# A change to a kernel

A Trainium2 kernel in raw Bass. Each change is traced through the code before it is run; then its result is given, and at the end why.

## The inputs

From the reference program:

~~~python
D_MODEL = 1024
BATCH = 1
SEQ = 256
DEPTH = 2
DEC_BATCH = 8
DEC_SEQ = 4
PAST_LEN = 1024
PAGE_SIZE = 128
C_CONV = 512
CONV_W = 31
N_HEADS = 8
N_KV = 2
HG = N_HEADS // N_KV
HEAD_DIM = 64
CMP_LEN = 32
CMP_STRIDE = 16
CMP_HID = 64
SLC_BLK = 64
N_SEL = 16
WINDOW = 512
ROPE_THETA = 10000.0
WIN_QBLK = 128
SLC_QBLK = 64
D_FF = ((-(-8 * D_MODEL // 3) + 255) // 256) * 256
ALPHA = (2.0 * DEPTH) ** 0.25
BETA = (8.0 * DEPTH) ** -0.25
LN_EPS = 1e-5
MASK_VALUE = -1e30
FORCE_SCORE = 1e4
KV_W = N_KV * HEAD_DIM
SPLIT_SIZES = (C_CONV, C_CONV, N_HEADS * HEAD_DIM, KV_W, KV_W, KV_W, KV_W, KV_W, KV_W, 3 * N_HEADS, D_MODEL, D_MODEL)
D_IN = sum(SPLIT_SIZES)
SCALE = HEAD_DIM ** -0.5
kernel_name = 'hybrid_conformer_nsa_decode_step'
~~~

The reference program's inputs, by name, type and shape:

~~~text
x_prompt: float32 [1, 256, 1024]
x_sample: float32 [8, 4, 1024]
cache_cmp_k: float32 [2, 80, 128, 2, 64]
cache_cmp_v: float32 [2, 80, 128, 2, 64]
cache_slc_k: float32 [2, 80, 128, 2, 64]
cache_slc_v: float32 [2, 80, 128, 2, 64]
state_win_k: float32 [2, 8, 512, 2, 64]
state_win_v: float32 [2, 8, 512, 2, 64]
state_conv: float32 [2, 8, 30, 512]
page_table: int32 [8, 8]
w_in: float32 [2, 1024, 4376]
cmp_pe_k: float32 [2, 32, 64]
cmp_w1_k: float32 [2, 32, 64, 64]
cmp_w2_k: float32 [2, 64, 64]
cmp_pe_v: float32 [2, 32, 64]
cmp_w1_v: float32 [2, 32, 64, 64]
cmp_w2_v: float32 [2, 64, 64]
conv_w: float32 [2, 31, 512]
conv_b: float32 [2, 512]
conv_ln_g: float32 [2, 512]
conv_ln_b: float32 [2, 512]
w_conv_out: float32 [2, 512, 1024]
w_attn_out: float32 [2, 512, 1024]
w_o: float32 [2, 1024, 1024]
ln1_g: float32 [2, 1024]
ln1_b: float32 [2, 1024]
w_gate: float32 [2, 1024, 2816]
w_up: float32 [2, 1024, 2816]
w_down: float32 [2, 2816, 1024]
ln2_g: float32 [2, 1024]
ln2_b: float32 [2, 1024]
~~~

## The kernel

This version passes the check below. Parts that the changes do not touch are left out, as marked.

~~~python
from contextlib import ExitStack
import numpy as np
import concourse.bass as bass
from concourse import mybir
F32 = mybir.dt.float32
F32R = mybir.dt.float32r
I32 = mybir.dt.int32
ALU = mybir.AluOpType
ACT = mybir.ActivationFunctionType
AX = mybir.AxisListType.X
P = 128
DEPTH, D_MODEL, SEQ, DEC_B, DEC_T = 2, 1024, 256, 8, 4
TOK = SEQ + DEC_B * DEC_T
NEW = DEC_B * DEC_T
PAST, PAGE, POOL = 1024, 128, 80
C_CONV, CONV_W = 512, 31
N_HEADS, N_KV, HD = 8, 2, 64
HG = N_HEADS // N_KV
CMP_LEN, STRIDE, SLC_BLK, WINDOW = 32, 16, 64, 512
D_FF = 2816
ALPHA = (2.0 * DEPTH) ** 0.25
EPS = 1e-5
SCALE = HD ** -0.5
MASKED = -1e30
GELU_C = 0.7978845608028654
KD = D_MODEL // P
KC = C_CONV // P
KF = D_FF // P
NCMP_P = (SEQ - CMP_LEN) // STRIDE + 1
NCMP_S = (PAST + DEC_T - CMP_LEN) // STRIDE + 1
PAGES = PAST // PAGE
HALF = SEQ // P
TAIL = CONV_W - 1
CH_IN = 8 + 6 + 4 + 16
CH_MIX = KD
CH_WO = KD
CH_GU = 2 * KF
CH_DOWN = KF
CHUNKS = CH_IN + CH_MIX + CH_WO + CH_GU + CH_DOWN
O_MIX = CH_IN
O_WO = O_MIX + 2 * KD
O_GU = O_WO + KD
O_DOWN = O_GU + 2 * KF
OUTS = O_DOWN + KD
SLOTS = 3
PAIRS = 3
AHEAD = SLOTS + PAIRS
EARLY = 18
FIRST_GU = CH_IN + CH_MIX + CH_WO
LEAD = EARLY + PAIRS
PG_SLOTS = 3
SMALL = {}
_at = 0
for _n, _w in [("conv_w", KC * CONV_W), ("conv_b", KC), ("cg", KC), ("cb", KC), ("g1", KD), ("b1", KD), ("g2", KD),
               ("b2", KD), ("nsa", KD * 24), ("pek", 16), ("pev", 16)]:
    SMALL[_n] = slice(_at, _at + _w)
    _at += _w
N_SMALL = _at
CONST = {}
_at = 0
for _n, _w in [("ident", P), ("turn", P), ("mean_d", P), ("mean_c", P), ("group", P), ("cos", TOK), ("sin", TOK),
               ("causal", 2 * P), ("cmp_mask", HALF * 16), ("seen", HALF), ("new_mask", 2 * NEW), ("win_mask", 4),
               ("head", 8), ("spread", 2 * P), ("own_kv", 2), ("block", 14), ("masked", 14)]:
    CONST[_n] = slice(_at, _at + _w)
    _at += _w
N_CONST = _at
JOBS = [("g", 0)] + [("u", n) for n in range(4)] + [("g", 1)] + [("u", n) for n in range(4, 8)]
FILLS = {("g", 0): (2, 2, 1), ("g", 1): (1, 1, 1), ("u", 6): (0, 0, 1), ("u", 7): (0, 0, 1)}
C_WIN, C_NW, C_CMP, C_NS, C_SLC, C_END = 0, 512, 544, 608, 640, 1664
def make_constants():
    c = np.zeros((P, N_CONST), np.float32)
    r = np.arange(P)
    c[:, CONST["ident"]] = np.eye(P)
    turn = np.zeros((P, P))
    for m in range(P):
        turn[m + 32 if m % 64 < 32 else m - 32, m] = -1.0 if m % 64 < 32 else 1.0
    c[:, CONST["turn"]] = turn
    c[:, CONST["mean_d"]] = 1.0 / D_MODEL
    c[:, CONST["mean_c"]] = 1.0 / C_CONV
    c[:, CONST["group"]] = (r[:, None] // 16 == r[None, :] // 16)[:, :]
    c[:, CONST["group"]] = (r[:, None] // 16 == r[None, :] // 16) & (r[:, None] % 4 == r[None, :] % 4)
    pos = np.concatenate([np.arange(SEQ), np.tile(PAST + np.arange(DEC_T), DEC_B)]).astype(np.float32)
    inv = np.float32(10000.0) ** (-np.arange(HD // 2, dtype=np.float32) / np.float32(HD // 2))
    ang = (pos[None, :] * inv[r % 32][:, None]).astype(np.float32)
    c[:, CONST["cos"]] = np.cos(ang)
    c[:, CONST["sin"]] = np.sin(ang)
    c[:, CONST["causal"]][:, P:] = np.where(r[None, :] <= r[:, None], 0.0, MASKED)
    ends = np.arange(16) * STRIDE + CMP_LEN - 1
    for t in range(HALF):
        ok = (ends[None, :] <= (t * P + r)[:, None]) & (np.arange(16) < NCMP_P)[None, :]
        c[:, CONST["cmp_mask"]][:, t * 16:t * 16 + 16] = np.where(ok, 0.0, MASKED)
        c[:, CONST["seen"]][:, t] = ok.any(1)
    for gr in range(2):
        seq, step = gr * 4 + r // 32, r % 4
        k = np.arange(NEW)
        ok = (k[None, :] // 4 == seq[:, None]) & (k[None, :] % 4 <= step[:, None])
        c[:, CONST["new_mask"]][:, gr * NEW:(gr + 1) * NEW] = np.where(ok, 0.0, MASKED)
# ... lines 98 to 106 left out
def decoder_kernel(nc, xT, consts, page_table, weights, small, w1, w2, cmp_pages, slc_pages, win, past_u,
                   yT, kv_out, p_conv_out, s_conv_out, win_out):
    with ExitStack() as ctx:
        def tile(name, *free):
            return ctx.enter_context(nc.sbuf_tensor(name, [P] + list(free), F32))
        class Signal:
            def __init__(self, name, per_layer, unit=1, ahead=True):
                self.ahead = ahead
                self.sem, self.per_layer, self.unit, self.name = ctx.enter_context(nc.semaphore(name)), per_layer, unit, name
                self.count = 0
            def __call__(self, layer, k):
                assert (-self.per_layer if self.ahead else 0) < k <= self.per_layer, (self.name, k)
                return self.sem, layer * (self.per_layer * self.unit) + (self.per_layer * self.ahead + k) * self.unit
            def up(self, instruction):
                self.count += 1
                instruction.then_inc(self.sem, self.unit)
                return self.count
            def begin(self, eng):
                eng.sem_inc(self.sem, self.per_layer * self.unit)
            def end(self):
                assert self.count == self.per_layer, (self.name, self.count, self.per_layer)
        x_hi = ctx.enter_context(nc.sbuf_tensor("x_hi", [P, KD, TOK], F32R))
        x_lo = ctx.enter_context(nc.sbuf_tensor("x_lo", [P, KD, TOK], F32R))
# ... lines 130 to 146 left out
        nsa_hi = ctx.enter_context(nc.sbuf_tensor("nsa_hi", [P, KD, 24], F32R))
        nsa_lo = ctx.enter_context(nc.sbuf_tensor("nsa_lo", [P, KD, 24], F32R))
# ... lines 149 to 158 left out
        KCR, VCR, VSL, VWI, KSL, KWI = range(6)
# ... lines 160 to 187 left out
        w_hi = ctx.enter_context(nc.sbuf_tensor("w_hi", [P, PAIRS, 8, P], F32R))
        w_lo = ctx.enter_context(nc.sbuf_tensor("w_lo", [P, PAIRS, 8, P], F32R))
# ... lines 190 to 193 left out
        table = ctx.enter_context(nc.sbuf_tensor("table", [1, DEC_B * PAGES], I32))
        bank = [ctx.enter_context(nc.psum_tensor("proj%d" % i, [P, 512], F32)) for i in range(2)]
        ps_s = ctx.enter_context(nc.psum_tensor("ps_s", [P, 2, 512], F32))
        ps_w = ctx.enter_context(nc.psum_tensor("ps_w", [P, 512], F32))
        ps_t = ctx.enter_context(nc.psum_tensor("ps_t", [P, 2, 512], F32))
        ps_o = ctx.enter_context(nc.psum_tensor("ps_o", [P, 512], F32))
        ps_m = ps_t[:, 0, :]
        ps_g = ps_t[:, 1, :]
        turn_ps = [ps_s[:, 0, :], ps_s[:, 1, :], ps_g] * 2
        stat_ps = [a[:, 0:TOK] for a in (ps_g, ps_m, ps_s[:, 0], ps_s[:, 1], ps_s[:, 0], ps_s[:, 1])]
        def k(name):
            return cst[:, CONST[name]]
        def s(name):
            return sm[:, SMALL[name]]
# ... lines 208 to 211 left out
        def slot_loads(slot, total_, slots):
            return len(range(slot, total_, slots))
# ... lines 214 to 230 left out
        w2_done = Signal("w2_done", 5)
# ... lines 232 to 240 left out
        upv_done = Signal("upv_done", 8)
        out_read = [Signal("out_read%d" % i, OUTS // 2) for i in range(2)]
        ACT_ORDER, DVE_ORDER, POOL_ORDER = 256, 512, 64
        act_order = Signal("act_order", ACT_ORDER)
# ... lines 245 to 303 left out
        x_in = ctx.enter_context(nc.semaphore("x_in"))
        first_hi = ctx.enter_context(nc.semaphore("first_hi"))
        first_lo = ctx.enter_context(nc.semaphore("first_lo"))
        const_in = ctx.enter_context(nc.semaphore("const_in"))
        table_in = ctx.enter_context(nc.semaphore("table_in"))
        zeroed = ctx.enter_context(nc.semaphore("zeroed"))
        carrier_pe = ctx.enter_context(nc.semaphore("carrier_pe"))
        carrier_sp = ctx.enter_context(nc.semaphore("carrier_sp"))
        y_stored = ctx.enter_context(nc.semaphore("y_stored"))
# ... lines 313 to 326 left out
        def before(i, total_, slots):
            if i >= slots:
                return i - slots, 0
            return max(range(i, total_, slots)), 1
        def last_use(j):
            n = j - (CHUNKS - CH_DOWN)
            if n < 0 or (8 * n + 8) % KF == 0:
                return out_done, last_out(j) + 1
            return down_used, n + 1 - sum((8 * m + 8) % KF == 0 for m in range(n))
        def page_user(i):
            return (h_done, i + 1) if i < 4 else (gpv_done, (i - 4) // 2 + 1)
        def layers(eng):
            return eng.Fori(0, DEPTH)
        block = ctx.enter_context(nc.Block())
        @block.sync
        def _(sp):
# ... lines 343 to 347 left out
            def wait_alone(sem, value):
                sp.wait_ge(sem, value)
                sp.sem_inc(carrier_sp, 1)
            def load_chunk(layer, j, source=None):
                slot = j % SLOTS
                user, back = before(j, CHUNKS, SLOTS)
                sp.wait_ge(*lo_ready(layer, user + 1 - back * CHUNKS))
                chunk_in[slot].up(sp.dma_start(wch[:, slot], weights[bass.ds(layer if source is None else source, 1), j].rearrange(
                    "a p (k n) -> p (a k) n", k=8)))
            def load_pages(layer, i, first=0, n=2 * PAGES):
# ... lines 358 to 363 left out
                def load_page(j):
                    page = sp.value_load(table[0:1, bass.ds((i % 4) * 2 * PAGES + j, 1)], min_val=0, max_val=POOL - 1)
                    sp.dma_start(pg[:, slot, bass.ds(j, 1)], source[bass.ds(layer, 1), bass.ds(page, 1)].rearrange(
                        "a b p n -> p (a b) n")).then_inc(pages_in[slot].sem, 16)
# ... lines 368 to 374 left out
            def load_window(layer, gr):
                wait_alone(*gpv_done(layer, gr))
                wait_alone(*win_stored(layer, gr))
                win_in.up(sp.dma_start(wn[:], win[bass.ds(layer, 1), 4 * gr:4 * gr + 4].rearrange("a b p n -> p (a b) n")))
            def load_past(layer):
                wait_alone(*conv_s_ready(layer, 0))
                wait_alone(*conv_stored(layer, 0))
                past_in.up(sp.dma_start(u_s[:], past_u[bass.ds(layer, 1)].rearrange("a p c b t -> p (a c) b t")))
# ... lines 383 to 405 left out
            def body(layer, more):
                for j in range(LEAD, CHUNKS):
# ... lines 408 to 422 left out
                    if more and n == 2 * PAGES:
                        load_window(layer + 1, 0)
                        load_past(layer + 1)
            lead(0, True)
            with sp.Fori(0, DEPTH - 1) as layer:
                body(layer, True)
                lead(layer + 1, False)
            body(DEPTH - 1, False)
# ... lines 431 to 439 left out
        def _(pool):
# ... lines 441 to 451 left out
            def low_part(layer, n):
                pool.wait_ge(*hi_ready(layer, n + 1))
                raw = wch[:, n % SLOTS].rearrange("p k n -> p (k n)")
                hi = w_hi[:, n % PAIRS].rearrange("p k n -> p (k n)")
                lo = w_lo[:, n % PAIRS].rearrange("p k n -> p (k n)")
                for part in range(4):
                    cols = slice(2 * part * P, 2 * (part + 1) * P)
                    last = nc.gpsimd.tensor_tensor(lo[:, cols], raw[:, cols], hi[:, cols].bitcast(F32), ALU.subtract)
                lo_ready.up(last)
# ... lines 461 to 463 left out
            with layers(pool) as layer:
                for n in range(PAIRS, EARLY + PAIRS):
                    low_part(layer, n)
                pool.wait_ge(*out_read[1](layer, KC))
                pool.wait_ge(*small_in(layer, 3))
                out = conv[:, :, SEQ:TOK].rearrange("p c (b t) -> p c b t", b=DEC_B)
                def tap_weight(w):
                    return w.unsqueeze(2).unsqueeze(3).broadcast_to([P, KC, DEC_B, DEC_T])
                def do(i):
                    pool.wait_ge(*pool_order(layer, pool_order.up(i)))
# ... lines 474 to 488 left out
        def _(pe):
# ... lines 490 to 493 left out
            pe.wait_ge(first_lo, KD)
            state = {"out": 0}
            def start_out(layer, o):
                assert o == state["out"]
                state["out"] += 1
                pe.wait_ge(*out_read[o % 2](layer, o // 2))
                return bank[o % 2][:, 0:TOK]
            def project_x(layer, o, j, first):
                ps = start_out(layer, o)
                pe.wait_ge(*lo_ready(layer, j + 1))
                hi, lo = w_hi[:, j % PAIRS], w_lo[:, j % PAIRS]
                for kb in range(KD):
                    if first is not None:
                        pe.wait_ge(*x_lo_ready(layer, first + kb + 1))
                    mm(ps, hi[:, kb], x_hi[:, kb], start=kb == 0, stop=False)
                    mm(ps, lo[:, kb], x_hi[:, kb], start=False, stop=False)
                    last = mm(ps, hi[:, kb], x_lo[:, kb], start=False, stop=kb == KD - 1)
                out_done.up(last)
            def down(layer, n):
                ps = start_out(layer, O_DOWN + n)
                for kb in range(KF):
                    if n == 0:
# ... lines 516 to 520 left out
                    hi, lo = w_hi[:, j % PAIRS, blk % 8], w_lo[:, j % PAIRS, blk % 8]
                    mm(ps, hi, hid_hi[:, kb], start=kb == 0, stop=False)
                    mm(ps, lo, hid_hi[:, kb], start=False, stop=False)
                    last = mm(ps, hi, hid_lo[:, kb], start=False, stop=kb == KF - 1)
                    if blk % 8 == 7 and kb < KF - 1:
                        down_used.up(last)
                out_done.up(last)
            def branch_out(layer, n):
                src_hi, src_lo = (conv_hi, conv_lo) if n < KD else (attn_hi, attn_lo)
                ps = start_out(layer, O_MIX + n)
                j = CH_IN + n // 2
                pe.wait_ge(*lo_ready(layer, j + 1))
                for kb in range(4):
                    if n == KD and kb in (0, 3):
                        pe.wait_ge(*attn_lo_ready(layer, 1 + kb // 3))
                    hi, lo = w_hi[:, j % PAIRS, 4 * (n % 2) + kb], w_lo[:, j % PAIRS, 4 * (n % 2) + kb]
                    mm(ps, hi, src_hi[:, kb], start=kb == 0, stop=False)
                    mm(ps, lo, src_hi[:, kb], start=False, stop=False)
                    last = mm(ps, hi, src_lo[:, kb], start=False, stop=kb == 3)
                out_done.up(last)
            def fill(layer):
                o = state["out"]
                if o < CH_IN:
                    project_x(layer, o, o, None)
                else:
                    if o == O_MIX:
                        pe.wait_ge(*conv_lo_ready(layer, 1))
                    branch_out(layer, o - O_MIX)
            def statistics(layer, n, source, mean, ready):
                ps = stat_ps[stat_done.count]
                for kb in range(n):
                    ready(kb)
                    last = mm(ps, mean, source[:, kb], start=kb == 0, stop=kb == n - 1)
                stat_done.up(last)
            def compress(layer, i):
                if i == 4:
                    pe.wait_ge(*xc_ready(layer, 1))
                    pe.wait_ge(*hs_ready(layer, 4))
                    for c in range(2):
                        for sp_ in range(8):
                            last = mm(ps_w[:, 32 * c:32 * c + 32], w1_sb[:, c, sp_], xc[:, c, sp_], start=sp_ == 0, stop=sp_ == 7)
                else:
                    slot = i % PG_SLOTS
                    pe.wait_ge(*pages_in[slot](layer, i // PG_SLOTS + 1))
                    if i < 2:
                        pe.wait_ge(*upt_ready(layer, 0))
                        pe.wait_ge(*us_read(layer, 0))
                    else:
                        pe.wait_ge(*hs_ready(layer, i - 1))
                    ps = (ps_t[:, 0], ps_w)[i % 2]
                    for c in range(2):
                        for sp_ in range(8):
                            moving = pg[:, slot, :, c * P + sp_ * 16:c * P + sp_ * 16 + 16]
                            last = mm(ps[:, 256 * c:256 * c + 256], w1_sb[:, c, sp_], moving, start=sp_ == 0, stop=sp_ == 7)
                h_done.up(last)
            def second(layer, i):
                pe.wait_ge(*hg_ready(layer, i + 1))
                pe.wait_ge(*cmp_ready(layer, i))
                g = hg[0:64, i % 2]
                pe.wait_ge(*gates_read(layer, 1))
                pe.sem_inc(carrier_pe, 1)
                if i == 4:
                    hk = g[:, 0].rearrange("e g b n -> e (g b n)")
                    hv = g[:, 1].rearrange("e g b n -> e (g b n)")
                    for gg in range(2):
                        mm(ps_o[64 * gg:64 * gg + 64, 0:16], w2_sb[0:64, 0], hk[:, 16 * gg:16 * gg + 16], start=True, stop=True)
                    last = mm(ps_o[0:32, 64:128], hv[:, 0:32], w2_sb[0:64, 1], start=True, stop=True)
                else:
                    for gg in range(2):
                        mm(ps_o[64 * gg:64 * gg + 64, 0:P], w2_sb[0:64, 0], g[:, 0, gg], start=True, stop=True)
                    for b in range(2):
                        for gg in range(2):
                            last = mm(ps_o[0:64, P + (2 * b + gg) * 64:P + (2 * b + gg) * 64 + 64], g[:, 1, gg, b],
                                      w2_sb[0:64, 1], start=True, stop=True)
                w2_done.up(last)
            def unit_scores(layer, u):
                c, t = divmod(u, HALF)
                n = P * (t + 1)
                if u % 4:
                    pe.wait_ge(*us_read(layer, u))
                else:
                    pe.wait_ge(*gpt_act(layer, u // 4 + 1))
                    pe.wait_ge(*gpt_dve(layer, u // 4 + 1))
                for g in range(2):
                    rows = slice(64 * g, 64 * g + 64)
                    toks = slice(t * P, t * P + P)
                    mm(ps_s[:, g, 0:n], q_rot[rows, c, toks], kv[rows, KSL, 0:n], start=True, stop=True)
                    mm(ps_s[:, g, 256:256 + n], q_rot[rows, c, toks], kv[rows, KWI, 0:n], start=True, stop=True)
                us_done.up(mm(ps_w[:, 0:32], q_raw[:, c, toks], kp_cmp[:, 0:32], start=True, stop=True))
            def unit_probs(u):
                base = (u % 2) * 1056
                return res[:, base:base + 1024].rearrange("p (a n) -> p a n", a=4), res[:, base + 1024:base + 1056]
            def unit_transpose(layer, u):
                t = u % HALF
                pr, pc = unit_probs(u)
                pe.wait_ge(*up_ready(layer, u + 1))
                if u % 4:
                    pe.wait_ge(*uo_ready(layer, u))
                else:
                    pe.wait_ge(*go_ready(layer, u // 4 + 1))
                for a in range(4):
                    for kt in range(t + 1):
                        at = (2 * a + kt) * P
                        pe.transpose(ps_t[:, at // 512, at % 512:at % 512 + P], pr[:, a, kt * P:kt * P + P], k("ident"))
                ut_done.up(pe.transpose(ps_o[0:32, P:2 * P], pc, k("ident")))
            def unit_values(layer, u):
                t = u % HALF
                pe.wait_ge(*upt_ready(layer, u + 1))
                mm(ps_o[:, 0:P], vp_cmp[0:32], sq[0:32, 1024:1024 + P], start=True, stop=False, skip_group_check=True)
                for g in range(2):
                    for br in range(2):
                        for kt in range(t + 1):
                            at = ((2 * g + br) * 2 + kt) * P
                            last = mm(ps_o[64 * g:64 * g + 64, 0:P], v_tok[:, br, kt, 64 * g:64 * g + 64], sq[:, at:at + P],
                                      start=False, stop=br == 1 and kt == t, skip_group_check=True)
                upv_done.up(last)
            def pages_of(gr, b):
                return (4 + 2 * gr + b // 2) % PG_SLOTS, (b % 2) * PAGES
            def group_scores(layer, gr):
                pe.wait_ge(*cmp_ready(layer, 5))
                if gr == 0:
                    pe.wait_ge(*sd_ready(layer, 1))
                else:
                    pe.wait_ge(*us_read(layer, 4))
                    pe.wait_ge(*upt_ready(layer, 4))
                for b in range(4):
                    mm(ps_m[32 * b:32 * b + 32, 32:32 + NCMP_S], qs_raw[:, 4 * gr + b], k_cmp[:, 4 * gr + b, 0:NCMP_S],
                       start=True, stop=True)
                qn = qs_rot[:, 4 * gr:4 * gr + 4].rearrange("p b g h t -> p (b g h t)")
                mm(ps_m[:, 0:32], qn, kv[:, KWI, SEQ:TOK], start=True, stop=True)
                gm_done.up(mm(ps_m[:, 96:128], qn, kv[:, KSL, SEQ:TOK], start=True, stop=True))
                for b in range(4):
                    if b % 2 == 0:
                        i = 4 + 2 * gr + b // 2
                        pe.wait_ge(*pages_in[i % PG_SLOTS](layer, i // PG_SLOTS + 1))
                    slot, first = pages_of(gr, b)
                    for h in range(2):
                        mm(ps_s[32 * b:32 * b + 32, h, :], qs_rot[:, 4 * gr + b], pg[:, slot, first + 4 * h:first + 4 * h + 4, 0:P],
                           start=True, stop=True)
                pe.wait_ge(*win_in(layer, gr + 1))
                for b in range(4):
                    last = mm(ps_w[32 * b:32 * b + 32, :], qs_rot[:, 4 * gr + b], wn[:, b, 0:WINDOW], start=True, stop=True)
                gs_done.up(last)
            def group_sum(layer, gr):
                pe.wait_ge(*gimp(layer, gr + 1))
                if gr == 0:
                    pe.wait_ge(*spread_read(layer, 1))
                gsum_done.up(mm(ps_g[:, 0:14], k("group"), imp[:, 1, 0:14], start=True, stop=True))
            def group_transpose(layer, gr):
                pe.wait_ge(*gp_ready(layer, gr + 1))
                for i in range(8):
                    pe.transpose(ps_s[:, i // 4, (i % 4) * P:(i % 4) * P + P], res[:, C_SLC + i * P:C_SLC + i * P + P], k("ident"))
                for j in range(4):
                    pe.transpose(ps_w[:, j * P:j * P + P], res[:, C_WIN + j:C_WIN + WINDOW:4], k("ident"))
                gt_done.up(pe.transpose(ps_m[:, 0:P], res[:, C_NW:C_NW + P], k("ident")))
            def group_values(layer, gr):
                pe.wait_ge(*gpt_act(layer, gr + 1))
                pe.wait_ge(*gpt_dve(layer, gr + 1))
                if gr:
                    pe.wait_ge(*uo_ready(layer, 4))
                for i in range(13):
                    for b in range(4):
                        slot, first = pages_of(gr, b)
                        if i < 8:
                            v = pg[:, slot, first + i, P:2 * P]
                        elif i < 12:
                            v = wn[:, b, WINDOW + (i - 8) * P:WINDOW + (i - 8) * P + P]
                        else:
                            v = v_misc[:, 4 * gr + b]
                        last = mm(ps_o[32 * b:32 * b + 32, 0:P], sq[:, i * P + 32 * b:i * P + 32 * b + 32], v, start=i == 0, stop=i == 12)
                gpv_done.up(last)
            def group_turn(layer, gr):
                pe.wait_ge(*gcopy_ready(layer, gr + 1))
                gout_turned.up(pe.transpose(ps_o[:, P:2 * P], group_rows, k("ident")))
            with layers(pe) as layer:
                state["out"] = 0
                for o in range(8):
                    project_x(layer, o, o, -KD if o == 0 else None)
                pe.wait_ge(*nsa_ready(layer, 1))
                pe.wait_ge(*uo_ready(layer, 0))
                for kb in range(KD):
                    dst = ps_o[0:24, 0:TOK]
                    mm(dst, nsa_hi[:, kb], x_hi[:, kb], start=kb == 0, stop=False)
                    mm(dst, nsa_lo[:, kb], x_hi[:, kb], start=False, stop=False)
# ... lines 705 to 720 left out
                compress(layer, 1)
                second(layer, 0)
                compress(layer, 2)
                second(layer, 1)
                for i in range(6):
                    if i == 0:
                        pe.wait_ge(*out_read[0](layer, 9))
                        pe.wait_ge(*out_read[1](layer, 9))
                    if i == 2:
                        pe.wait_ge(*bias_ready(layer, 1))
                    if i >= 3:
                        pe.wait_ge(*roped(layer, i - 2))
                    src = k_raw[:, i] if i < 2 else q_raw[:, i - 2]
                    turned.up(mm(turn_ps[i][:, 0:TOK], k("turn"), src, start=True, stop=True))
                pe.wait_ge(*roped(layer, 4))
                for br, src in enumerate((VSL, VWI)):
# ... lines 737 to 742 left out
                compress(layer, 3)
                second(layer, 2)
                fill(layer)
                second(layer, 3)
                compress(layer, 4)
                pe.wait_ge(*conv_ready(layer, 1))
                pe.wait_ge(*conv_s_ready(layer, 1))
                pe.wait_ge(*roped(layer, 6))
                statistics(layer, KC, conv, k("mean_c"), lambda kb: None)
                second(layer, 4)
                fill(layer)
                statistics(layer, KC, sqv, k("mean_c"), lambda kb: pe.wait_ge(*squared(layer, kb // 2 + 1)))
                pe.wait_ge(*centered(layer, 2))
                for gr in range(2):
                    last = mm(ps_g[:, 24 * gr:24 * gr + 24], k("spread")[P - NEW:, gr * P:gr * P + P], gates[P - NEW:, 2], start=True, stop=True)
                spread_done.up(last)
                pe.wait_ge(*qs_ready(layer, 1))
                steps = {"g": (group_scores, group_transpose, group_values), "u": (unit_scores, unit_transpose, unit_values)}
                group_scores(layer, 0)
                for at, (kind, n) in enumerate(JOBS):
                    fills = FILLS.get((kind, n), (0, 1, 1))
                    for _f in range(fills[0]):
                        fill(layer)
                    if kind == "g":
                        group_sum(layer, n)
                    for _f in range(fills[1]):
                        fill(layer)
                    if kind == "u" and n % 4 == 0:
                        group_turn(layer, n // 4)
                    steps[kind][1](layer, n)
                    if at + 1 < len(JOBS):
                        next_kind, m = JOBS[at + 1]
                        steps[next_kind][0](layer, m)
                    for _f in range(fills[2]):
                        fill(layer)
                    steps[kind][2](layer, n)
                for n in range(KD):
                    branch_out(layer, KD + n)
                for which in range(2):
                    if which == 0:
                        for n in range(KD):
                            project_x(layer, O_WO + n, CH_IN + CH_MIX + n, 0 if n == 0 else None)
                        first = O_WO
                    else:
                        for n in range(2 * KF):
                            project_x(layer, O_GU + n, CH_IN + CH_MIX + CH_WO + n, KD if n == 0 else None)
                        for n in range(KD):
                            down(layer, n)
                        first = O_DOWN
                    def summed(kb):
                        pe.wait_ge(*out_read[(first + kb) % 2](layer, (first + kb) // 2 + 1))
                    statistics(layer, KD, resv, k("mean_d"), summed)
                    statistics(layer, KD, sqv, k("mean_d"), lambda kb: pe.wait_ge(*squared(layer, 3 + 4 * which + kb // 2)))
            for sig in (out_done, down_used, gates_turned, gout_turned, gates_done, turned, v_turned, bias_done, h_done, w2_done, stat_done, spread_done, gm_done, gs_done,
                        gsum_done, gt_done, gpv_done, us_done, ut_done, upv_done):
                sig.end()
        @block.scalar
        def _(act):
            owned = (act_order, conv_hi_ready, attn_hi_ready, hid_hi_ready, gates_act, hi_ready, bias_half, x_hi_ready, gates_read, xc_ready, v_ready, h1_ready, hsq_ready, hth_ready, cmp_ready, squared, sd_ready,
                     swish_ready, gexp1, gwin_ready, gexp2, gpt_act, uexp, upt_ready, ax_ready, x_ready, ffn_tanh)
            for sig in owned + (out_read[0], out_read[1], kv_stored, conv_stored, win_stored):
                sig.begin(act)
            act.wait_ge(x_in, 16)
            now = {}
            for c in range(KD):
                nc.scalar.activation(x_hi[:, c], resv[:, c], ACT.Copy).then_inc(first_hi, 1)
            def high_part(layer, n):
                user, back = before(n, CHUNKS, PAIRS)
                act.wait_ge(*chunk_in[n % SLOTS](layer, n // SLOTS + 1))
                signal, count = last_use(user)
                act.wait_ge(*signal(layer, count - back * signal.per_layer))
                hi_ready.up(nc.scalar.activation(w_hi[:, n % PAIRS].rearrange("p k n -> p (k n)"),
                                                 wch[:, n % SLOTS].rearrange("p k n -> p (k n)"), ACT.Copy))
            def do(out, in_, func, sig=None, wait=True, **kw):
                i = nc.scalar.activation(out, in_, func, **kw)
                sig = sig or act_order
                n = sig.up(i)
                if wait:
                    act.wait_ge(*sig(now["layer"], n))
            def read_out(o, out, func, wait=False, **kw):
                act.wait_ge(*out_done(now["layer"], o + 1))
                i = nc.scalar.activation(out, bank[o % 2][:, 0:TOK], func, **kw)
                i.then_inc(out_read[o % 2].sem, 1)
            def h1_copy(layer, i):
                act.wait_ge(*h_done(layer, i + 1))
                act.wait_ge(*hs_ready(layer, i - 1))
                if i == 4:
                    do(h1[0:64, 0].rearrange("e a b c n -> e (a b c n)")[:, 0:64], ps_w[64:128, 0:64], ACT.Copy, h1_ready)
                    return
                ps = (ps_t[:, 0], ps_w)[i % 2]
                for g in range(2):
                    src = ps[64:128, :].rearrange("e (c m n) -> e c m n", c=2, n=16)[:, :, :, 8 * g:8 * g + 8]
                    dst = h1[0:64, i % 2, :, g, :, 0:64].rearrange("e c b (j n) -> e c b j n", n=8)
                    src = src.rearrange("e c (b j) n -> e c b j n", b=2)
                    for c in range(2):
                        do(dst[:, c], src[:, c], ACT.Copy, h1_ready if g and c else None, wait=g and c)
            def gelu_act(layer, i):
                n = 64 if i == 4 else 512
                hsf = hs[0:64].rearrange("e a b c n -> e (a b c n)")[:, 0:n]
                gf = gel[0:64].rearrange("e a b c n -> e (a b c n)")[:, 0:n]
                act.wait_ge(*hs_ready(layer, i + 1))
                do(gf, hsf, ACT.Square, hsq_ready)
                act.wait_ge(*hin_ready(layer, i + 1))
                do(gf, gf, ACT.Tanh, hth_ready, scale=GELU_C)
            def second_out(layer, i):
                act.wait_ge(*w2_done(layer, i + 1))
                if i == 4:
                    act.wait_ge(*us_done(layer, 0))
                    act.wait_ge(*upv_done(layer, 0))
                    for g in range(2):
                        do(kp_cmp[64 * g:64 * g + 64, 16 * g:16 * g + 16], ps_o[64 * g:64 * g + 64, 0:16], ACT.Copy, scale=0.5, wait=False)
                    do(vp_cmp[0:32].rearrange("p (g d) -> p g d", g=2)[:, 0], ps_o[0:32, 64:128], ACT.Copy,
                       scale=k("own_kv")[0:32, 0:1])
                    do(vp_cmp[0:32].rearrange("p (g d) -> p g d", g=2)[:, 1], ps_o[0:32, 64:128], ACT.Copy,
                       scale=k("own_kv")[0:32, 1:2])
                    do(vp_cmp[0:32], vp_cmp[0:32], ACT.Copy, cmp_ready, scale=0.5)
                    return
                b = 2 * i
                do(k_cmp[:, b:b + 2], ps_o[:, 0:P].rearrange("p (b n) -> p b n", b=2), ACT.Copy, scale=0.5, wait=False)
                v = ps_o[0:64, P:3 * P].rearrange("p (b n) -> p b n", b=2)
                do(v_misc[32:64, b:b + 2], v[0:32], ACT.Copy, scale=0.5, wait=False)
                do(v_misc[64:95, b:b + 2], v[32:63], ACT.Copy, cmp_ready, scale=0.5)
            def norm_sd_squares(layer, which, source, n):
                for part in range(n // 2):
                    cols = slice(2 * part * TOK, 2 * (part + 1) * TOK)
                    act.wait_ge(*centered(layer, (4 * which - 2 if which else 0) + part + 1))
                    do(sq[:, cols], source[:, cols], ACT.Square, squared, wait=False)
            def norm_sd_root(layer, which):
                act.wait_ge(*stat_done(layer, 2 * which + 2))
                do(rstd, stat_ps[2 * which + 1], ACT.Sqrt, sd_ready, bias=eps[:, 0:1])
            def unit_act(layer, u, part):
# ... lines 874 to 883 left out
                else:
# ... lines 885 to 891 left out
                    do(dst, src, ACT.Copy, wait=False)
                    do(sq[0:32, 1024:1024 + P], ps_o[0:32, P:2 * P], ACT.Copy, upt_ready)
            def group_act(layer, gr, part):
                if part == 0:
# ... lines 896 to 915 left out
            with layers(act) as layer:
                now["layer"] = layer
                between = iter(range(EARLY, O_MIX + KD))
                def fill_out():
                    o = next(between)
                    if o >= O_MIX:
                        if o % 2:
                            high_part(layer, CH_IN + (o - O_MIX) // 2 + PAIRS)
                        return
                    dst = gate_a[:, o - 18] if o < 26 else gate_b[:, o - 26]
                    read_out(o, dst, ACT.Tanh, scale=0.5)
                    high_part(layer, o + PAIRS)
                def chunk_read(o):
                    high_part(layer, o + PAIRS)
                for n in range(KC):
                    if n >= 2:
                        act.wait_ge(*out_read[1](layer, n - 1))
                    read_out(2 * n, sig_u[:, n % 2], ACT.Tanh, scale=0.5)
                    chunk_read(2 * n)
                    chunk_read(2 * n + 1)
                act.wait_ge(*gates_done(layer, 1))
                do(gates_f[0:24], ps_o[0:24, 0:TOK], ACT.Tanh, gates_act, scale=0.5)
                act.wait_ge(*kv_stored(layer, 0))
                for o, dst in zip(range(8, 18), [kv[:, KCR], kv[:, VCR], k_raw[:, 0], kv[:, VSL], k_raw[:, 1], kv[:, VWI]]
# ... lines 940 to 952 left out
                second_out(layer, 0)
                act.wait_ge(*out_read[0](layer, 5))
                act.wait_ge(*out_read[1](layer, 5))
                for c in range(2):
                    for g in range(2):
# ... lines 958 to 992 left out
                def window_out(gr):
                    act.wait_ge(*win_in(layer, gr + 1))
                    act.dma_start(win_out[bass.ds(layer, 1), 4 * gr:4 * gr + 4].rearrange("a b p n -> p (a b) n"), wn[:]).then_inc(win_stored.sem, 16)
# ... lines 996 to 1001 left out
                for at, (kind, n) in enumerate(JOBS):
                    fills = FILLS.get((kind, n), (0, 1, 1))
                    for _f in range(fills[1]):
                        fill_out()
# ... lines 1006 to 1026 left out
                for which in range(2):
# ... lines 1028 to 1037 left out
                    else:
                        for i in range(KF):
                            act.wait_ge(*out_done(layer, O_GU + 2 * i + 1))
                            if i >= 2:
                                act.wait_ge(*out_read[0](layer, O_GU // 2 + i - 1))
                            do(act_t[:, i % 2], bank[0][:, 0:TOK], ACT.Tanh, ffn_tanh, wait=False, scale=0.5)
                            high_part(layer, FIRST_GU + 2 * i + PAIRS)
                            high_part(layer, FIRST_GU + 2 * i + PAIRS + 1)
                            act.wait_ge(*out_read[1](layer, O_GU // 2 + i + 1))
                            do(hid_hi[:, i], act_g[:, i % 2], ACT.Copy, hid_hi_ready, wait=False)
                            if i == 2:
# ... lines 1049 to 1065 left out
                    act.wait_ge(*x_ready(layer, KD * which + KD))
                    do(x_hi[:, KD - 1], resv[:, KD - 1], ACT.Copy, x_hi_ready, wait=True)
                high_part(layer + 1, 2)
                act.sem_inc(act_order.sem, ACT_ORDER - act_order.count)
# ... lines 1070 to 1073 left out
        def _(dve):
# ... lines 1075 to 1083 left out
            now = {}
            def do(i, sig=None, wait=True):
                sig = sig or dve_order
                n = sig.up(i)
                if wait:
                    dve.wait_ge(*sig(now["layer"], n))
            def read_out(o, i, wait=True):
                i.then_inc(out_read[o % 2].sem, 1)
                if wait:
                    dve.wait_ge(*out_read[o % 2](now["layer"], o // 2 + 1))
            def convolve(n):
                for _ in range(n):
# ... lines 1096 to 1107 left out
            def compress_dve(layer, i, fill=0):
# ... lines 1109 to 1121 left out
                else:
                    ps = (ps_t[:, 0], ps_w)[i % 2]
                    for c in range(2):
                        for g in range(2):
                            src = ps[0:64, 256 * c:256 * c + 256].rearrange("e (m n) -> e m n", n=16)[:, :, 8 * g:8 * g + 8]
                            do(v.scalar_tensor_tensor(
                                out=hs[0:64, c, g].rearrange("e b (j n) -> e (b j) n", n=8), in0=src, scalar=h_bias[0:64, c:c + 1],
# ... lines 1129 to 1148 left out
            def center(layer, which, source, n):
                dve.wait_ge(*stat_done(layer, 2 * which + 1))
                ps = stat_ps[2 * which]
                for part in range(n // 2):
                    two = source[:, 2 * part:2 * part + 2]
                    do(v.tensor_tensor(two, two, ps.unsqueeze(1).broadcast_to([P, 2, TOK]), ALU.subtract), centered, wait=False)
                dve.wait_ge(*centered(layer, centered.count))
            def normalise(layer, which, source, n):
                dve.wait_ge(*sd_ready(layer, which + 1))
                do(v.reciprocal(rstd, rstd))
                for part in range(n // 2):
                    two = source[:, 2 * part:2 * part + 2]
                    do(v.tensor_tensor(two, two, rstd.unsqueeze(1).broadcast_to([P, 2, TOK]), ALU.mult), normed, wait=False)
# ... lines 1162 to 1196 left out
            def unit_out(layer, u):
                c, t = divmod(u, HALF)
                dve.wait_ge(*upv_done(layer, u + 1))
                do(v.tensor_copy(attn[:, c, t * P:t * P + P], ps_o[:, 0:P]), uo_ready)
            def group_first(layer, gr):
                dve.wait_ge(*gm_done(layer, gr + 1))
                dve.wait_ge(*ut_done(layer, 4 * gr))
                cmpv = res[:, C_CMP:C_CMP + NCMP_S]
                nmask = k("new_mask")[:, gr * NEW:(gr + 1) * NEW]
                do(v.tensor_scalar(cmpv, ps_m[:, 32:32 + NCMP_S], SCALE, None, ALU.mult), wait=False)
                do(v.memset(res[:, C_CMP + NCMP_S:C_NS], 0.0), wait=False)
                do(v.scalar_tensor_tensor(out=res[:, C_NW:C_CMP], in0=ps_m[:, 0:32], scalar=SCALE, in1=nmask, op0=ALU.mult, op1=ALU.add), wait=False)
                do(v.scalar_tensor_tensor(out=res[:, C_NS:C_SLC], in0=ps_m[:, 96:128], scalar=SCALE, in1=nmask, op0=ALU.mult, op1=ALU.add))
                do(v.tensor_reduce(share[:, 0:1], cmpv, AX, ALU.max))
                do(v.tensor_scalar(top[:, 0:1], share[:, 0:1], -1.0, None, ALU.mult), gneg1)
# ... lines 1212 to 1214 left out
                def every4(first):
                    return res[:, C_CMP + first:C_CMP + first + 53:4]
# ... lines 1217 to 1236 left out
            def group_second(layer, gr):
                dve.wait_ge(*gexp2(layer, gr + 1))
                do(v.reciprocal(total[:, 1:3], total[:, 1:3]))
                do(v.tensor_tensor(share[:, 1:3], total[:, 1:3], gates_s[:, gr, 1:3], ALU.mult))
                do(v.tensor_scalar(res[:, C_NS:C_END], res[:, C_NS:C_END], share[:, 1:2], None, ALU.mult))
                do(v.tensor_scalar(res[:, C_WIN:C_CMP], res[:, C_WIN:C_CMP], share[:, 2:3], None, ALU.mult), gp_ready)
            def group_third(layer, gr):
                dve.wait_ge(*gt_done(layer, gr + 1))
                dve.wait_ge(*upv_done(layer, 4 * gr))
                do(v.tensor_copy(sq[:, 1024:1536], ps_w[:, :]), wait=False)
                do(v.tensor_copy(sq[:, 1536:1664], ps_m[:, 0:P]), gpt_dve)
            def group_copy(layer, gr):
                dve.wait_ge(*gpv_done(layer, gr + 1))
                do(v.tensor_copy(group_rows, ps_o[:, 0:P]), gcopy_ready)
            def group_out(layer, gr):
                if gr == 0:
                    dve.wait_ge(*conv_stored(layer, 2))
                dve.wait_ge(*gout_turned(layer, gr + 1))
                for g in range(2):
                    rows = slice(64 * g, 64 * g + 64)
                    src = ps_o[rows, P:2 * P].rearrange("p (b g h t) -> p g b h t", b=4, g=2, h=HG)[:, g]
                    first = SEQ + 16 * gr
                    dst = attn[rows, :, first:first + 16].rearrange("p h (b t) -> p b h t", b=4)
                    do(v.tensor_copy(dst, src), go_ready if g else None)
            with layers(dve) as layer:
# ... lines 1262 to 1265 left out
                def take_u(c):
                    dve.wait_ge(*out_read[0](layer, c + 1))
                    su = sig_u[:, c % 2]
                    do(v.tensor_scalar(su, su, 0.5, 0.5, ALU.mult, ALU.add))
                    o = 2 * c + 1
                    dve.wait_ge(*out_done(layer, o + 1))
                    do(v.tensor_tensor(u_p[:, c, TAIL:TAIL + SEQ], bank[1][:, 0:SEQ], su[:, 0:SEQ], ALU.mult), wait=False)
                    read_out(o, v.tensor_tensor(u_s[:, c, :, TAIL:], bank[1][:, SEQ:TOK].rearrange("p (b t) -> p b t", b=DEC_B),
                                                su[:, SEQ:TOK].rearrange("p (b t) -> p b t", b=DEC_B), ALU.mult))
                now["taps"] = iter([(c, tap) for c0 in (0, 2) for tap in range(CONV_W) for c in (c0, c0 + 1)])
# ... lines 1276 to 1299 left out
                for i in range(6):
# ... lines 1301 to 1303 left out
                    do(v.tensor_tensor(rope_t, turn_ps[i][:, 0:TOK], k("sin"), ALU.mult), wait=False)
                    do(v.tensor_tensor(dst, src, k("cos"), ALU.mult))
                    do(v.tensor_tensor(dst, dst, rope_t, ALU.add), roped)
                compress_dve(layer, 2, fill=12)
                compress_dve(layer, 3, fill=12)
                convolve(8)
                for gg in range(2):
                    rows = slice(64 * gg, 64 * gg + 64)
                    for src, dst in ((q_raw, qs_raw), (q_rot, qs_rot)):
                        for hh in range(HG):
                            i = v.tensor_copy(dst[rows, :, gg, hh], src[rows, hh, SEQ:TOK].rearrange("p (b t) -> p b t", b=DEC_B))
                            do(i, qs_ready if gg and dst is qs_rot and hh == HG - 1 else None, wait=False)
                compress_dve(layer, 4)
                center(layer, 0, conv, KC)
# ... lines 1318 to 1324 left out
                def merge(n):
                    gate = (gate_a[:, n] if n < KD else gate_b[:, n - KD])
                    o = O_MIX + n
                    dve.wait_ge(*out_done(layer, o + 1))
                    read_out(o, v.scalar_tensor_tensor(out=gate, in0=gate, scalar=1.0, in1=bank[o % 2][:, 0:TOK],
                                                       op0=ALU.add, op1=ALU.mult))
                def fill_out():
                    o = next(outs)
                    if o >= O_MIX:
                        merge(o - O_MIX)
                def low_attention(i, blocks):
                    dve.wait_ge(*attn_hi_ready(layer, i + 1))
                    do(v.tensor_tensor(attn_lo[:, blocks], attn[:, blocks], attn_hi[:, blocks].bitcast(F32), ALU.subtract), attn_lo_ready)
# ... lines 1338 to 1344 left out
                for at, (kind, n) in enumerate(JOBS):
# ... lines 1346 to 1348 left out
                    if at == 0:
                        dve.wait_ge(*conv_stored(layer, 2))
                        dve.wait_ge(*conv_hi_ready(layer, 1))
                        do(v.tensor_tensor(conv_lo[:].rearrange("p k t -> p (k t)"), swish,
                                           conv_hi[:].rearrange("p k t -> p (k t)").bitcast(F32), ALU.subtract), conv_lo_ready)
                    fills = FILLS.get((kind, n), (0, 1, 1))
                    for _f in range(fills[0] + fills[1]):
                        fill_out()
# ... lines 1357 to 1370 left out
                def low_features(c, n, source):
                    dve.wait_ge(*x_hi_ready(layer, n + 1))
                    do(v.tensor_tensor(x_lo[:, c], source[:, c], x_hi[:, c].bitcast(F32), ALU.subtract), x_lo_ready, wait=False)
# ... lines 1374 to 1379 left out
                def low_hidden(i):
                    dve.wait_ge(*hid_hi_ready(layer, i + 1))
                    do(v.tensor_tensor(hid_lo[:, i], act_g[:, i % 2], hid_hi[:, i].bitcast(F32), ALU.subtract), hid_lo_ready)
                for which in range(2):
                    if which == 1:
                        for i in range(KF):
                            o = O_GU + 2 * i
                            dve.wait_ge(*ffn_tanh(layer, i + 1))
                            read_out(o, v.scalar_tensor_tensor(out=act_g[:, i % 2], in0=act_t[:, i % 2], scalar=1.0, in1=bank[0][:, 0:TOK],
                                                               op0=ALU.add, op1=ALU.mult))
                            dve.wait_ge(*out_done(layer, o + 2))
                            read_out(o + 1, v.tensor_tensor(act_g[:, i % 2], act_g[:, i % 2], bank[1][:, 0:TOK], ALU.mult))
                            if i:
                                low_hidden(i - 1)
# ... lines 1394 to 1396 left out
                    for n in range(KD):
                        o = first + n
                        dve.wait_ge(*out_done(layer, o + 1))
                        read_out(o, v.scalar_tensor_tensor(out=resv[:, n], in0=bank[o % 2][:, 0:TOK], scalar=0.5, in1=resv[:, n],
                                                           op0=ALU.mult, op1=ALU.add), wait=False)
                    center(layer, 1 + which, resv, KD)
# ... lines 1403 to 1414 left out
    def blocks(w):
        return w.reshape(w.shape[0] // P, P, w.shape[1] // P, P).transpose(0, 2, 1, 3)
# ... lines 1417 to 1433 left out
        def cols(v):
            return v.reshape(-1, P).T
        def halves(w):
            return w.reshape(2, 8, 2, HD, -1).transpose(2, 3, 1, 0, 4).reshape(P, -1)
# ... lines 1438 to 1444 left out
    def cmp_layout(c):
        return c.reshape(DEPTH, POOL, 8, 8, 2, 2, HD).transpose(0, 1, 4, 6, 3, 5, 2).reshape(DEPTH, POOL, P, P)
# ... lines 1447 to 1457 left out
_OUTS = {"yT": (P, KD, TOK), "kv_out": (DEPTH, P, 6, TOK), "p_conv_out": (DEPTH, P, KC, TAIL),
# ... lines 1459 to 1473 left out
def kernel(**inputs):
    import concourse.bacc as bacc
    from concourse.bass_utils import run_bass_kernel_spmd
    arrays = _arrange(inputs)
    nc = bacc.Bacc("TRN2", target_bir_lowering=False, num_devices=1)
    args = {n: nc.dram_tensor(n + "_in", a.shape, mybir.dt.from_np(a.dtype), kind="ExternalInput").ap() for n, a in arrays.items()}
    outs = {n: nc.dram_tensor(n, shape, F32, kind="ExternalOutput").ap() for n, shape in _OUTS.items()}
    decoder_kernel(nc, **args, **outs)
    r = run_bass_kernel_spmd(nc, [{n + "_in": a for n, a in arrays.items()}], core_ids=[0])
    return _restore({n: np.asarray(r.results[0][n]) for n in _OUTS})
~~~

## The check

Each version is built for the chip and then run in the instruction-level simulator with its race detector on. The run must end, and the outputs must be finite and agree with the reference within bounds. A version can fail by a data race, a semaphore race, a deadlock, NaN or inf, wrong values, a read of memory that it has not written, or a refusal by the build. The simulator fills memory that was never written with NaN and refuses most reads of bytes that still belong to an earlier tile. The race detector takes semaphore waits and drains, with what follows from them, as order. Queue order serves between TensorE's matmuls and transposes, except in the row-tile case below; on another engine it does not order a compute instruction's write after an earlier compute instruction's read, whatever the distance. It also counts as data races, when nothing orders them, two engines on one PSUM bank and 32-partition quadrant, reads included; two matmuls from different row tiles of one tiling mode into one bank and quadrant; and two Pool instructions in which different Q7 cores both read or both write the same 16 partitions, the cores being counted from each operand's start partition. A wait on an engine's compute instruction covers its earlier compute instructions. Most reads of SBUF or PSUM bytes last written under another tensor's name are refused, padding included.

## Change 1, to the kernel above

~~~diff
--- before.py
+++ after.py
@@ -64,6 +64,7 @@
     CONST[_n] = slice(_at, _at + _w)
     _at += _w
 N_CONST = _at
+STEADY = {("second", 0): 20, ("second", 3): 16, ("g", 1): 28, ("u", 5): 15, ("u", 6): 9, ("u", 7): 20, "norm": 24}
 JOBS = [("g", 0)] + [("u", n) for n in range(4)] + [("g", 1)] + [("u", n) for n in range(4, 8)]
 FILLS = {("g", 0): (2, 2, 1), ("g", 1): (1, 1, 1), ("u", 6): (0, 0, 1), ("u", 7): (0, 0, 1)}
 C_WIN, C_NW, C_CMP, C_NS, C_SLC, C_END = 0, 512, 544, 608, 640, 1664
@@ -552,6 +553,9 @@
                     ready(kb)
                     last = mm(ps, mean, source[:, kb], start=kb == 0, stop=kb == n - 1)
                 stat_done.up(last)
+            def keep_busy(n, ps=None):
+                for _ in range(n):
+                    mm((ps_m if ps is None else ps)[:, 0:P], k("mean_d"), k("cos")[:, 0:P], start=True, stop=True)
             def compress(layer, i):
                 if i == 4:
                     pe.wait_ge(*xc_ready(layer, 1))
@@ -574,6 +578,10 @@
                             last = mm(ps[:, 256 * c:256 * c + 256], w1_sb[:, c, sp_], moving, start=sp_ == 0, stop=sp_ == 7)
                 h_done.up(last)
             def second(layer, i):
+                if ("second", i) in STEADY:
+                    o = state["out"]
+                    pe.wait_ge(*out_read[o % 2](layer, o // 2))
+                    keep_busy(STEADY["second", i], bank[o % 2])
                 pe.wait_ge(*hg_ready(layer, i + 1))
                 pe.wait_ge(*cmp_ready(layer, i))
                 g = hg[0:64, i % 2]
@@ -612,6 +620,7 @@
                 return res[:, base:base + 1024].rearrange("p (a n) -> p a n", a=4), res[:, base + 1024:base + 1056]
             def unit_transpose(layer, u):
                 t = u % HALF
+                keep_busy(STEADY.get(("u", u), 0))
                 pr, pc = unit_probs(u)
                 pe.wait_ge(*up_ready(layer, u + 1))
                 if u % 4:
@@ -667,6 +676,7 @@
                     pe.wait_ge(*spread_read(layer, 1))
                 gsum_done.up(mm(ps_g[:, 0:14], k("group"), imp[:, 1, 0:14], start=True, stop=True))
             def group_transpose(layer, gr):
+                keep_busy(STEADY.get(("g", gr), 0))
                 pe.wait_ge(*gp_ready(layer, gr + 1))
                 for i in range(8):
                     pe.transpose(ps_s[:, i // 4, (i % 4) * P:(i % 4) * P + P], res[:, C_SLC + i * P:C_SLC + i * P + P], k("ident"))
@@ -793,6 +803,7 @@
                         pe.wait_ge(*out_read[(first + kb) % 2](layer, (first + kb) // 2 + 1))
                     statistics(layer, KD, resv, k("mean_d"), summed)
                     statistics(layer, KD, sqv, k("mean_d"), lambda kb: pe.wait_ge(*squared(layer, 3 + 4 * which + kb // 2)))
+                    keep_busy(STEADY["norm"])
             for sig in (out_done, down_used, gates_turned, gout_turned, gates_done, turned, v_turned, bias_done, h_done, w2_done, stat_done, spread_done, gm_done, gs_done,
                         gsum_done, gt_done, gpv_done, us_done, ut_done, upv_done):
                 sig.end()
~~~

### Trace

1. Hunks in order.
- `STEADY`: filler counts per site.
- `keep_busy(n, ps)`: n fp32 matmuls, `mean_d` [128,128] against `cos[:, 0:128]`, `start=True, stop=True`, into `ps[:, 0:128]` on all 128 partitions. The default target is `ps_m = ps_t[:, 0, :]`. No semaphore increment.
- `second`, i = 0 and 3: a wait on `out_read[o % 2]` at `o // 2`, then 20 or 16 fillers into `bank[o % 2]`.
- `unit_transpose`: 15, 9, 20 fillers into `ps_m` for u = 5, 6, 7, ahead of its waits.
- `group_transpose`: 28 fillers into `ps_m` for gr = 1, ahead of `gp_ready`.
- Norm loop: 24 fillers into `ps_m` after the second `statistics`, for which = 0 and 1.

2. Operands. Both are SBUF slices of `cst`, already read by TensorE (`k("mean_d")` in `statistics`, `k("ident")`). `cos` is 288 wide, so 0:128 is in range. The output is 128 fp32 columns, inside one bank. Signal counts are unchanged, so every `end()` assertion still holds. No new allocation.

3. `second` fillers. The wait is the same one `start_out` makes for output o: `out_read[o % 2](layer, o // 2)`. For second 0, o is 18 if lines 705 to 720 finish outputs 8 to 17, as the later waits `out_read[0](layer, 9)` suggest: bank 0, count 9, so reads of 0, 2, …, 16 are done. For second 3, one `fill` has run, so o = 19: bank 1, count 9, which the rope loop has already awaited. The real output 19 restarts with `start=kb == 0`, behind the fillers in TensorE queue order. The bank is free in both cases. Could the earlier wait at second 0 block? ScalarE reads outputs 8 to 17 before `second_out(layer, 0)`, so it does not depend on `w2_done` 1; lines 940 to 952 are left out.

4. `unit_transpose`, u = 5. Who last read bank 0 of `ps_t`? Unit 4's transposes write `ps_t[:, at // 512, ...]`, and ScalarE copies them out in `unit_act`, ending with `upt_ready`. The TensorE order in the job loop is transpose(4), scores(5), fill, values(4), fills, transpose(5). `unit_values(4)` holds `pe.wait_ge(*upt_ready(layer, u + 1))`, count 5, which covers ScalarE's earlier copies of unit 4. The fillers come after it. u = 6 follows `upt_ready` 6 and u = 7 follows `upt_ready` 7 in the same way. The later transposes overwrite the filler columns in queue order. `unit_first` and `unit_second` are left out; the printed unit scores go to `ps_s` and `ps_w`. Closed on the `upt_ready` wait.

5. `group_transpose`, gr = 1. `group_scores(1)` writes `ps_m[:, 0:128]`, and `group_first` reads it on VectorE after `gm_done` 2. Do the fillers overwrite scores still being read? Job ("g", 1) runs fills, `group_sum(1)`, a fill, then the transpose. `group_sum` holds `pe.wait_ge(*gimp(layer, gr + 1))`. The `gimp` increment is in the left-out part of `group_first`, after the printed `ps_m` reads. As a VectorE signal it covers them. No fault from the printed lines.

6. Norm fillers: which bank do the statistics use? `stat_ps` is (ps_g, ps_m, ps_s0, ps_s1, ps_s0, ps_s1), indexed by `stat_done.count`. Counts 0 and 1 belong to the conv norm. which = 0 uses entries 2 and 3, which = 1 uses 4 and 5, all `ps_s`. So `center` and `norm_sd_root` (`stat_ps[2 * which + 1]`, entries 3 and 5) read `ps_s` banks, not `ps_m`. No collision with the norm's own readers.

7. Earlier readers of `ps_m` at that point. The last are unit 7's copies, covered by `upt_ready` 8 in `unit_values(7)`. `group_third` reads are covered by `gpt_dve` 2 in `group_values(1)`. The conv variance read is covered by `sd_ready` 1 in `group_scores(0)`. All precede the fillers on TensorE.

8. After the which = 1 fillers. In layer 0, the next users of `ps_m` are TensorE writes in layer 1 (`compress` 0 into `ps_t[:, 0]`), in queue order, and their readers wait on `h_done`, which covers earlier matmuls. The Trainium skill, "TensorE: Matmul & The Clock Gate", states that matmuls start and finish in program order. In layer 1 the trailing fillers have no reader at all.

9. Written-bits. Each filler's start flag clears the bits of its bank. Is a group open there? `statistics` closes before the fillers, projection groups are closed between outputs, and the `skip_group_check` group lives in `ps_o`. Does useful data in `ps_m` survive across a filler site? Steps 4, 5 and 7 show it consumed beforehand. Fillers use the full array, while neighbours in `second` use 64 rows and target `ps_o`, a different bank.

10. Weighing. Every filler site follows a TensorE wait that covers the bank's last reader, and it precedes only TensorE writes. The riskiest access is the group 1 filler into `ps_m[:, 0:P]`, closed by `pe.wait_ge(*gimp(layer, gr + 1))` in `group_sum`. The residual risk is a data race from a reader in left-out lines. The forecast is a pass.

Verdict before the run: it passes the check (chance of passing: 85 in 100).

### Result

The version passed the check. It also gave the right result on a Trainium2 chip.

## Why change 1 passed

A near version failed with a data race:

~~~text
PsumBankConflict: PSUM bank conflict (core 0): Activation READ(ps_o) and the earlier PE WRITE(ps_o) both use PSUM bank 7, partitions 0-31, and nothing orders them: the earlier instruction is PE instruction #629 and engine Activation is only synchronized with PE instructions through #589.
Prior Instruction I-5764 :  PE Matmult out=[dt.float32@ps_o_set+384:[[512, 128], [1, 128]]] in=[dt.float32@cst_set+640:[[1868, 128], [1, 128]], dt.float32@cst_set+256:[[1868, 128], [1, 128]]] start_tensor_calc=True stop_tensor_calc=True tile_size=(128, 128) tile_position=(0, 0) 
[cut]
~~~

From that version to this one:

~~~diff
--- before.py
+++ after.py
@@ -554,7 +554,7 @@
                     last = mm(ps, mean, source[:, kb], start=kb == 0, stop=kb == n - 1)
                 stat_done.up(last)
-            def keep_busy(n):
+            def keep_busy(n, ps=None):
                 for _ in range(n):
-                    mm(ps_o[:, 384:512], k("mean_d"), k("cos")[:, 0:P], start=True, stop=True)
+                    mm((ps_m if ps is None else ps)[:, 0:P], k("mean_d"), k("cos")[:, 0:P], start=True, stop=True)
             def compress(layer, i):
                 if i == 4:
@@ -579,5 +579,8 @@
                 h_done.up(last)
             def second(layer, i):
-                keep_busy(STEADY.get(("second", i), 0))
+                if ("second", i) in STEADY:
+                    o = state["out"]
+                    pe.wait_ge(*out_read[o % 2](layer, o // 2))
+                    keep_busy(STEADY["second", i], bank[o % 2])
                 pe.wait_ge(*hg_ready(layer, i + 1))
                 pe.wait_ge(*cmp_ready(layer, i))
~~~

The fillers hold because each lands in a PSUM bank that no other engine is using. The rule is in the message and in the Trainium skill, "PSUM — Partial Sum Buffer": two engines on one bank and 32-partition quadrant collide even at disjoint columns.

The site most exposed is the head of `second`. The near version wrote `mm(ps_o[:, 384:512], ...)` there. The message's I-5764 is that filler: output `ps_o_set+384`, inputs `cst_set+640` (`cos`) and `cst_set+256` (`mean_d`), bank 7. ScalarE read `ps_o` while synchronized only through PE #589, short of #629. The reading instruction is cut. The gap of 40 equals the 24 matmuls of the `fill` after `second` 2 plus the 16 fillers of `second` 3. The reader is therefore likely a copy in `second_out(layer, 2)`, which waits only for `w2_done` 3, meeting the fillers of `second` 3.

The real `ps_o` matmuls in `second` are protected by `pe.wait_ge(*cmp_ready(layer, i))` and `pe.wait_ge(*gates_read(layer, 1))`. The near fillers stood ahead of both.

The passing version aims them at `bank[o % 2]` behind `pe.wait_ge(*out_read[o % 2](layer, o // 2))`, the wait `start_out` uses: count 9 for o = 18 and o = 19. Whether `second` 0 fails without that wait: not run. The other sites use `ps_m`, after `upt_ready` or `gimp` waits.

The trace in hindsight. Step 3 decided it: the `out_read[o % 2]` wait frees the projection bank, and its counts hold (nine reads of 0 to 16, nine of 1 to 17). Step 10 ranked the group 1 filler riskiest, while the near run broke on the `ps_o` target, likely in `second` 3.

Several steps rested on left-out lines: o = 18 and the deadlock question in step 3, the source of the `unit_act` copies in step 4, the place of the `gimp` increment in step 5, and the next user of `ps_m` in step 8. The pass with the race detector on settles the doubt about an unseen reader of `ps_m` and the doubt about blocking.

To carry over. When filler matmuls are added ahead of a function's waits, find the last ScalarE or VectorE reader of the target PSUM bank and quadrant, and the TensorE wait that covers it before the fillers. Unused columns of a bank are not free space.
